# A change to a kernel

A Trainium2 kernel in Tile. Each change is traced through the code before it is run; then its result is given, and at the end why.

## The inputs

From the reference program:

~~~python
D_MODEL = 2048
BATCH = 1
SEQ = 256
DEPTH = 1
DEC_BATCH = 8
DEC_SEQ = 1
PAST_LEN = 2048
PAGE_SIZE = 128
POOL_WINDOWS = (2, 4, 8, 16)
N_POOL_GROUPS = len(POOL_WINDOWS)
POOL_GROUP_DIM = D_MODEL // 8
POOL_DIM = N_POOL_GROUPS * POOL_GROUP_DIM
POOL_BUF = max(POOL_WINDOWS) - 1
GDN_HEAD_DIM = 128
GDN_HEADS = D_MODEL // GDN_HEAD_DIM
GDN_DIM = GDN_HEADS * GDN_HEAD_DIM
QKV_DIM = 3 * GDN_DIM
CONV_WIDTH = 4
CONV_BUF = CONV_WIDTH - 1
CHUNK = 64
D_FF = -(-8 * D_MODEL // (3 * 256)) * 256
PLE_DIM = 256
EPS = 1e-6
POOL_OFF = 0
QKV_OFF = POOL_OFF + POOL_DIM
Z_OFF = QKV_OFF + QKV_DIM
A_OFF = Z_OFF + GDN_DIM
B_OFF = A_OFF + GDN_HEADS
GP_OFF = B_OFF + GDN_HEADS
GG_OFF = GP_OFF + D_MODEL
IN_COLS = GG_OFF + D_MODEL
kernel_name = "pool_gdn_gated_hybrid_step"
_drawn_inputs = setup_inputs
def setup_inputs(seed: int = 0) -> dict:
    key = jax.random.key(seed)
    ks = jax.random.split(key, 24)
    nrm = lambda k, s, sc: jax.random.normal(k, s, jnp.float32) * sc
    L = DEPTH
    u = jax.random.uniform(ks[10], (L, GDN_HEADS), jnp.float32)
    dt = jnp.exp(u * (math.log(0.1) - math.log(1e-3)) + math.log(1e-3))
    return {
        "x_prompt": nrm(ks[0], (BATCH, SEQ, D_MODEL), 1.0),
        "x_sample": nrm(ks[1], (DEC_BATCH, DEC_SEQ, D_MODEL), 1.0),
        "p_prompt": nrm(ks[2], (L, BATCH, SEQ, PLE_DIM), 1.0),
        "p_sample": nrm(ks[3], (L, DEC_BATCH, DEC_SEQ, PLE_DIM), 1.0),
        "state_pool": nrm(ks[4], (L, DEC_BATCH, POOL_BUF, POOL_DIM), 1.0),
        "state_conv": nrm(ks[5], (L, DEC_BATCH, CONV_BUF, QKV_DIM), 1.0),
        "state_ssm": nrm(ks[6], (L, DEC_BATCH, GDN_HEADS, GDN_HEAD_DIM, GDN_HEAD_DIM), 0.1),
        "norm_mix": 1.0 + nrm(ks[7], (L, D_MODEL), 0.02),
        "w_in": nrm(ks[8], (L, D_MODEL, IN_COLS), D_MODEL ** -0.5),
        "pool_w": nrm(ks[9], (L, N_POOL_GROUPS, POOL_GROUP_DIM, POOL_GROUP_DIM), POOL_GROUP_DIM ** -0.5),
        "pool_scale": 1.0 + nrm(ks[11], (L, POOL_DIM), 0.02),
        "conv_w": nrm(ks[12], (L, CONV_WIDTH, QKV_DIM), CONV_WIDTH ** -0.5),
        "a_log": jnp.log(jax.random.uniform(ks[13], (L, GDN_HEADS), jnp.float32, 1.0, 16.0)),
        "dt_bias": dt + jnp.log(-jnp.expm1(-dt)),
        "gdn_norm": 1.0 + nrm(ks[14], (L, GDN_HEAD_DIM), 0.02),
        "w_pool_up": nrm(ks[15], (L, POOL_DIM, D_MODEL), POOL_DIM ** -0.5),
        "w_gdn_up": nrm(ks[16], (L, GDN_DIM, D_MODEL), GDN_DIM ** -0.5),
        "w_o": nrm(ks[17], (L, D_MODEL, D_MODEL), D_MODEL ** -0.5),
        "norm_ffn": 1.0 + nrm(ks[18], (L, D_MODEL), 0.02),
        "w_gate_up": nrm(ks[19], (L, D_MODEL, 2 * D_FF), D_MODEL ** -0.5),
        "w_down": nrm(ks[20], (L, D_FF, D_MODEL), D_FF ** -0.5),
        "w_ple": nrm(ks[21], (L, PLE_DIM, D_MODEL), PLE_DIM ** -0.5),
        "w_ple_gate": nrm(ks[22], (L, D_MODEL, D_MODEL), D_MODEL ** -0.5),
        "norm_final": 1.0 + nrm(ks[23], (D_MODEL,), 0.02),
    }
def setup_inputs(seed=0):
    import zlib
    import numpy as np
    out = dict(_drawn_inputs(seed))
    spreads = {}
    factors = {'pool_scale': 6.626, 'gdn_norm': 8.0, 'norm_ffn': 4.567, 'norm_final': 2.884}
    for name, (base, spread) in spreads.items():
        noise = np.random.default_rng([zlib.crc32(name.encode()), seed]).standard_normal(out[name].shape)
        drawn = base * np.exp(spread * noise) if base else spread * noise
        out[name] = __import__('jax').numpy.asarray(drawn.astype(out[name].dtype))
    for name, factor in factors.items():
        out[name] = (out[name] * factor).astype(out[name].dtype)
    return out
~~~

## The kernel

This version passes the check below. Parts that the changes do not touch are left out, as marked.

~~~python
from contextlib import ExitStack
import concourse.bass as bass
import concourse.tile as tile
from concourse import mybir
from concourse.masks import make_identity
from concourse._compat import with_exitstack
F32 = mybir.dt.float32
F32R = mybir.dt.float32r
AF = mybir.ActivationFunctionType
ALU = mybir.AluOpType
AX = mybir.AxisListType
P = 128
W1, W2, W3 = 6, 3, 7
WA, WB, WC, WD = 4, 5, 6, 2
TP = 256
NS = 8
NT = TP + NS
D = 2048
KT = D // P
H = 16
HD = 128
DFF = 5632
EPS = 1e-6
WIN = (2, 4, 8, 16)
KB = 2
NL = 4
J0 = 1
XC = ((0,256),(256,512),(512,1024),(1024,1536),(1536,2048))
NP = 1
PA = ('DVE', 'Activation', 'Pool')
PINS = [PA, PA, (), (), (), (), (), ()]
GH = 4
def bc(ap, shape):
    return ap.broadcast_to(shape)
class Step:
    def __init__(self, ctx, tc, ins, outs):
        self.ctx, self.tc, self.nc = ctx, tc, tc.nc
        self.i, self.o = ins, outs
        nc = self.nc
        ps = bass.MemoryType.PSUM
        self.cp = ctx.enter_context(tc.tile_pool(name="cp", bufs=1))
        self.big = ctx.enter_context(tc.tile_pool(name="big", bufs=6))
        self.wp = ctx.enter_context(tc.tile_pool(name="wp", bufs=4))
        self.ev = ctx.enter_context(tc.tile_pool(name="ev", bufs=4))
        self.accp = ctx.enter_context(tc.tile_pool(name="accp", bufs=5, space=ps))
        self.psp = ctx.enter_context(tc.tile_pool(name="psp", bufs=3, space=ps))
        self.dp = ctx.enter_context(tc.tile_pool(name="dp", bufs=2, space=bass.MemoryType.DRAM))
# ... lines 48 to 61 left out
    def pin(self, n0):
        ins = self.nc.cur_bb.bb.instructions
        for k in range(n0, len(ins)):
            e = ins[k].engine
            if str(e).split(".")[-1] in self.pins:
                for j in range(k - 1, -1, -1):
                    if ins[j].engine == e:
                        self.tc.add_manual_dep(ins[k], ins[j].name, mybir.DependencyInfo(
                            mybir.DependencyClass.NoSync, mybir.DependencyReason.DATA), reason="order")
                        break
    def step(self, gen):
        n0 = len(self.nc.cur_bb.bb.instructions)
        c = next(gen, None)
        self.pin(n0)
        if c is None:
            return True, 0
        if c > 0:
            self.budget -= c
            return False, 0
        return False, int(-c)
    def tick(self):
        self.budget = min(self.budget + self.rate, 2 * self.rate)
        for lane in list(self.lanes):
            lane[1] -= 1
            if lane[1] > 0:
                continue
            done, lane[1] = self.step(lane[0])
            if done:
                self.lanes.remove(lane)
        if self.post and self.budget > 0:
            cost, fn = self.post.pop(0)
            n0 = len(self.nc.cur_bb.bb.instructions)
            fn()
            self.pin(n0)
            self.budget -= cost
        if self.wait > 0:
            self.wait -= 1
        while self.main and self.budget > 0 and not self.wait:
            done, self.wait = self.step(self.main[0])
            if done:
                self.main.pop(0)
    def lane(self, gen):
        self.lanes.append([gen, 0])
    def drain(self):
        while self.post or self.lanes or self.main:
            self.budget = 1e9
            if self.post:
                self.post.pop(0)[1]()
            for lane in list(self.lanes):
                if self.step(lane[0])[0]:
                    self.lanes.remove(lane)
            if self.main and self.step(self.main[0])[0]:
                self.main.pop(0)
        self.budget, self.wait = 0.0, 0
    def e4(self, name, dt=F32):
        return self.ev.tile([P, 4 * NT], dt, tag="e4", name=self.nm(name))
    def e1(self, name, w=NT):
        return self.ev.tile([P, 16 + NT], F32, tag="e1", name=self.nm(name), bufs=8)[:, :w]
    def nm(self, s):
        self.n += 1
        return f"{s}_{self.n}"
    def B(self, name, dt=F32):
        return self.big.tile([P, KT * NT], dt, tag="B", name=self.nm(name))
    def B3(self, name, dt=F32):
        return self.B(name, dt).rearrange("p (k t) -> p k t", t=NT)
    def L3(self, name):
        return self.late.tile([P, KT, NT], F32R, tag="L", name=self.nm(name), bufs=1)
    def ps(self, name):
        return self.psp.tile([P, 512], F32, tag="ps", name=self.nm(name))
    def add(self, out, a, b, eng=None):
        (eng or self.nc.vector).tensor_tensor(out=out, in0=a, in1=b, op=ALU.add)
    def sub(self, out, a, b, eng=None):
        (eng or self.nc.vector).tensor_tensor(out=out, in0=a, in1=b, op=ALU.subtract)
    def mul(self, out, a, b, eng=None):
        (eng or self.nc.vector).tensor_tensor(out=out, in0=a, in1=b, op=ALU.mult)
    def stt(self, out, a, s, b, op0=ALU.mult, op1=ALU.add):
        self.nc.vector.scalar_tensor_tensor(out=out, in0=a, scalar=s, in1=b, op0=op0, op1=op1)
    def ts(self, out, a, s1, s2=None, op0=ALU.mult, op1=None, eng=None):
        kw = {} if op1 is None else {"op1": op1}
        (eng or self.nc.vector).tensor_scalar(out=out, in0=a, scalar1=s1, scalar2=s2, op0=op0, **kw)
    def act(self, out, a, f, **kw):
        self.nc.scalar.activation(out, a, f, **kw)
    def copy(self, out, a):
        self.nc.scalar.activation(out, a, AF.Copy)
    def scl(self, out, a, s):
        self.nc.scalar.activation(out, a, AF.Identity, scale=s)
    def dma(self, out, in_):
        self.tc.keep_in_program_order(self.nc.sync.dma_start(out, in_))
    def mm(self, out, lhsT, rhs, start=True, stop=True, pin=True):
        ins = self.nc.tensor.matmul(out, lhsT, rhs, start=start, stop=stop)
        if pin:
            self.tc.keep_in_program_order(ins)
    def tr(self, out, in_):
        k = in_.shape[0]
        self.tc.keep_in_program_order(self.nc.tensor.transpose(out=out, in_=in_, identity=self.ident[:k, :k]))
    def split(self, hi, lo, src):
        self.copy(hi, src)
        self.sub(lo, src, hi.bitcast(F32))
    def powr(self, out, in_, e):
        n = in_.shape[1]
        t = self.mhalf if e < 0 else self.phalf
        self.nc.gpsimd.tensor_tensor(out=out, in0=in_, in1=t[: in_.shape[0], :n], op=ALU.pow)
    def stream(self):
        i = self.i
        w_in = i["w_in"][0]
        def cols(src, r0, K, c0, n=512):
            for k in range(0, K, KB):
                yield src, r0 + k, min(KB, K - k), c0, n
        wi = lambda c0: cols(w_in, 0, KT, c0)
        for hg in range(4):
            for part in (1, 0, 2, 3):
                yield from wi(1024 + part * D + hg * 512)
        yield from wi(9248)
        yield from wi(9248 + 512)
        yield from wi(0)
        yield from wi(512)
        yield from wi(9248 + 1024)
        yield from cols(i["pool_w"][0].rearrange("g k n -> (g k) n"), 0, 8, 0, 256)
        for mg in range(4):
            if mg == 3:
                yield from wi(9248 + 1536)
            yield from cols(i["w_pool_up"][0], 0, 8, 512 * mg)
        for mg in range(4):
            yield from wi(11296 + 512 * mg)
            yield from cols(i["w_gdn_up"][0], 0, KT, 512 * mg)
        for mg in range(4):
            yield from cols(i["w_o"][0], 0, KT, 512 * mg)
        for g0, ng in ((0, 4), (4, 4), (8, 3)):
            for g in range(g0, g0 + ng):
                for c0 in (512 * g, DFF + 512 * g):
                    yield from cols(i["w_gate_up"][0], 0, KT, c0)
            for mg in range(4):
                yield from cols(i["w_down"][0], 4 * g0, 4 * ng, 512 * mg)
        for mg in range(4):
            yield from cols(i["w_ple_gate"][0], 0, KT, 512 * mg)
            yield from cols(i["w_ple"][0], 0, 2, 512 * mg)
    def wload(self):
        a = next(self.strm, None)
        if a is None:
            return
        src, k0, nk, c0, n = a
        raw = self.wp.tile([P, KB, 512], F32, tag="wr", name=self.nm("wr"), bufs=3)[:, :nk, :n]
        self.nc.sync.dma_start(raw, src[k0 * P:(k0 + nk) * P, c0:c0 + n].rearrange("(k p) c -> p k c", p=P))
        self.raws.append((raw, nk, n))
    def first(self, n):
        return self.tc.high_priority(offset=n) if n else ExitStack()
    def wsplit(self):
        n0 = len(self.nc.cur_bb.bb.instructions)
        with self.first(self.PW):
            self.wsplit_()
        if self.nsp <= NP:
            self.pin(n0)
        self.LA = min(self.LA + (self.nsp > NL), self.LM)
    def wsplit_(self):
        raw, nk, n = self.raws.pop(0)
        hi = self.wp.tile([P, KB, 512], F32R, tag="wh", name=self.nm("wh"))[:, :nk, :n]
        lo = self.wp.tile([P, KB, 512], F32R, tag="wl", name=self.nm("wl"))[:, :nk, :n]
        self.nsp += 1
        if self.pool_every and self.nsp % self.pool_every == 0:
            self.copy(hi, raw)
            self.sub(lo, raw, hi.bitcast(F32), self.nc.gpsimd)
        else:
            self.split(hi, lo, raw)
        self.pre.append((hi, lo))
    def wblock(self):
        while len(self.pre) < self.LA:
# ... lines 228 to 232 left out
        while len(self.raws) < self.LD:
            n = len(self.raws)
            self.wload()
            if len(self.raws) == n:
                break
        return self.pre.pop(0)
    def gemm(self, K, xh, xl, evac):
        accs = [self.accp.tile([P, 512], F32, tag="acc", name=self.nm("acc"))[:, :NT] for _ in range(4)]
        for k0 in range(0, K, KB):
            nk = min(KB, K - k0)
            wh, wl = self.wblock()
            for m in range(4):
                for kk in range(nk):
                    k = k0 + kk
                    h = wh[:, kk, m * P:(m + 1) * P]
                    l = wl[:, kk, m * P:(m + 1) * P]
                    self.mm(accs[m], h, xh[:, k], start=(k == 0), stop=False, pin=False)
                    self.mm(accs[m], h, xl[:, k], start=False, stop=False, pin=False)
                    self.mm(accs[m], l, xh[:, k], start=False, stop=(k == K - 1), pin=False)
                if k0 + nk == K:
                    with self.first(self.PE_):
                        evac(m, accs[m])
                self.tick()
    def consts(self):
        nc, cp, i = self.nc, self.cp, self.i
        c = lambda shape, name, dt=F32: cp.tile(shape, dt, name=name)
        self.ident = c([P, P], "ident")
        make_identity(nc, self.ident)
        self.ones = c([P, P], "ones")
        nc.vector.memset(self.ones, 1.0)
        self.mhalf = c([P, 64], "mhalf")
        nc.vector.memset(self.mhalf, -0.5)
        self.copy(c([P, 1], "warm"), self.ones[:, 0:1])
    def consts2(self):
        nc, cp, i = self.nc, self.cp, self.i
        c = lambda shape, name, dt=F32: cp.tile(shape, dt, name=name)
# ... lines 269 to 291 left out
    def params_load(self):
        nc, i = self.nc, self.i
        self.nrow = self.cp.tile([16, P], F32, name="nrow")
        self.dma(self.nrow, i["norm_mix"][0].rearrange("(k p) -> k p", p=P))
    def params(self):
        pp = self.ps("prm")
        self.tr(pp[:, :16], self.nrow)
        self.nm_col = self.cp.tile([P, 16], F32, name="nmcol")
        self.nc.vector.tensor_copy(self.nm_col, pp[:, :16])
        self.g_mix = lambda k: self.nm_col[:, k:k + 1]
    def params2(self):
        nc, i = self.nc, self.i
        rows = self.e4("prow")[:41, :P]
        for r, (nm, n) in zip((0, 16, 32, 40), (("norm_ffn", 16), ("norm_final", 16),
                                                ("pool_scale", 8), ("gdn_norm", 1))):
            src = i[nm] if len(i[nm].shape) == 1 else i[nm][0]
            self.dma(rows[r:r + n, :], src.rearrange("(k p) -> k p", p=P))
        yield -8
        pp = self.ps("prm")
        self.tr(pp[:, :41], rows)
        yield -1
        pc = self.cp.tile([P, 41], F32, name="pcol")
        nc.vector.tensor_copy(pc, pp[:, :41])
        self.g_ffn = lambda k: pc[:, k:k + 1]
        self.g_fin = lambda k: pc[:, 16 + k:17 + k]
        self.p_sc = lambda k: pc[:, 32 + k:33 + k]
        self.g_gdn = pc[:, 40:41]
    def conv_load(self):
        nc, i = self.nc, self.i
        self.crow = self.e4("crow")[:96, :2 * P].rearrange("r (j p) -> r j p", j=2)
        for j in range(2):
            self.dma(self.crow[:, j, :], i["conv_w"][0, 2 * j:2 * j + 2].rearrange("i (t p) -> (i t) p", p=P))
    def conv_state(self):
        nc, cp, i, o = self.nc, self.cp, self.i, self.o
# ... lines 326 to 328 left out
        for j in range(2):
            self.tr(cpz[:, j * 96:(j + 1) * 96], self.crow[:, j, :])
        load = lambda r: self.dma(rows[r], st[:, r, :].rearrange("b (t p) -> t b p", p=P))
        rows = [self.e4("crows")[:48, :1024].rearrange("t (b p) -> t b p", b=NS)]
        load(0)
        yield -1
        self.cw = cp.tile([P, 4, 48], F32, name="cw")
        nc.vector.tensor_copy(self.cw.rearrange("p i t -> p (i t)"), cpz[:, :192])
        self.spre = cp.tile([P, 48, NS], F32, name="spre")
        yield -4
        for r in range(3):
            if r < 2:
                rows.append(self.e4("crows")[:48, :1024].rearrange("t (b p) -> t b p", b=NS))
                load(r + 1)
            p = self.ps("cst")[:, :384].rearrange("p (b t) -> p b t", b=NS)
# ... lines 344 to 350 left out
            else:
                tmp = self.e4("cstt")[:, :384].rearrange("p (t b) -> p t b", b=NS)
                self.mul(tmp, pv, w)
                self.add(self.spre, self.spre, tmp)
            if r < 2:
                yield -3
        self.dma(o["conv_s"][0, :, 0:2, :], i["state_conv"][0, :, 1:3, :])
    def load_x(self, between=None):
        nc, i = self.nc, self.i
        x = self.B("x")[:, :2 * D].rearrange("p (b d) -> p b d", b=2)
        xs = [self.e4("xs")[:NS, :1024] for _ in range(2)]
        for n, (c0, c1) in enumerate(XC):
            self.dma(x[:, :, c0:c1], i["x_prompt"][0, :, c0:c1].rearrange("(b p) d -> p b d", p=P))
            if c0 in (0, 1024):
                self.dma(xs[c0 // 1024], i["x_sample"][:, 0, c0:c0 + 1024])
            if between:
                between(n)
        return x, xs
    def xpose(self, x, xs, k):
        t = self.ps("xt")[:, :NT]
        for b in range(2):
            self.tr(t[:, b * P:(b + 1) * P], x[:, b, k * P:(k + 1) * P])
        c = (k % 8) * P
        self.tr(t[:, TP:NT], xs[k // 8][:, c:c + P])
        return t
    def input_norm(self, x, xs):
        nc = self.nc
        ssq = self.cp.tile([P, 3, 4], F32, name="ssq")
        nc.vector.memset(ssq, 0.0)
        self.hh = self.B3("hh", F32R)
        self.hl = self.B3("hl", F32R)
        sqj = self.e4("sqj")
        def tile_(k):
            t = self.xpose(x, xs, k)
            self.scl(self.hh[:, k], t, self.g_mix(k))
            self.stt(self.hl[:, k], t, self.g_mix(k), self.hh[:, k].bitcast(F32), ALU.mult, ALU.subtract)
        def squares(c):
            cs = slice(c * 512, c * 512 + 512)
            self.act(sqj[:, :512], x[:, 0, cs], AF.Square, accum_out=ssq[:, 0, c:c + 1])
            xc = (c % 2) * 512
            self.act(sqj[:NS, :512], xs[c // 2][:, xc:xc + 512], AF.Square, accum_out=ssq[:NS, 2, c:c + 1])
            nc.vector.scalar_tensor_tensor(out=sqj[:, 512:1024], in0=x[:, 1, cs], scalar=1.0, in1=x[:, 1, cs],
                                           op0=ALU.mult, op1=ALU.mult, accum_out=ssq[:, 1, c:c + 1])
        for k in range(2 * J0):
            tile_(k)
        yield -1
        for j in range(J0, 8):
            tile_(2 * j)
            yield -1
            tile_(2 * j + 1)
            yield -1
            if J0 <= j < J0 + 4:
                squares(j - J0)
            if j == 5:
                r = self.cp.tile([P, 3], F32, name="rin")
                nc.vector.tensor_reduce(r, ssq, axis=AX.X, op=ALU.add)
                self.ts(r, r, 1.0 / D, EPS, ALU.mult, ALU.add)
                self.powr(r, r, -0.5)
            if j == 6:
                p = self.spread_rows(r)
            yield -1
            if j == 6:
                self.rx = self.cp.tile([P, NT], F32, name="rx")
                self.copy(self.rx, p)
            yield -1
    def spread_rows(self, r):
        p = self.ps("rb")[:, :NT]
        for b in range(3):
            n = P if b < 2 else NS
            self.mm(p[:, b * P:b * P + n], r[:n, b:b + 1].broadcast_to([n, P]), self.ident[:n, :n])
        return p
    def decays(self):
        nc, cp, i = self.nc, self.cp, self.i
        pool = self.gw
        wv = lambda t: t[:, :KT * 32].rearrange("p (k c) -> p k c", k=KT)
        wab = wv(self.e4("wab"))
        self.dma(wab, i["w_in"][0, :, 9216:9248].rearrange("(k p) c -> p k c", p=P))
        alog = pool.tile([P, H], F32, name="alog", bufs=1)
        dtb = pool.tile([P, H], F32, name="dtb", bufs=1)
        self.dma(alog, i["a_log"][0:1, :].broadcast_to([P, H]))
        self.dma(dtb, i["dt_bias"][0:1, :].broadcast_to([P, H]))
        yield -5
        wabh, wabl = wv(self.e4("wabh", F32R)), wv(self.e4("wabl", F32R))
        self.split(wabh, wabl, wab)
        yield -2
        pa = self.ps("ab")[:32, :NT]
        for k in range(KT):
            self.mm(pa, wabh[:, k], self.hh[:, k], start=(k == 0), stop=False)
            self.mm(pa, wabh[:, k], self.hl[:, k], start=False, stop=False)
            self.mm(pa, wabl[:, k], self.hh[:, k], start=False, stop=(k == KT - 1))
            if k % 4 == 3:
                yield 0.3
        abf = self.e1("abf")[:32]
        self.mul(abf, pa, self.rx[:32])
        ab = pool.tile([P, 3, 32], F32, name="ab", bufs=1)
# ... lines 446 to 455 left out
        t = lambda n: pool.tile([P, 3, H], F32, name=n, bufs=1)
        self.beta = cp.tile([P, 3, H], F32, name="beta")
# ... lines 458 to 466 left out
        yield -2
        self.ts(s, e, 2.0, None, ALU.add)
        nc.vector.reciprocal(s, s)
        self.mul(s, s, e)
        self.mul(s2, s, s)
        self.ts(eb, eb, 1.0, None, ALU.add)
        nc.vector.reciprocal(self.beta, eb)
        self.ts(pl, s2, 1.0 / 17, 1.0 / 15, ALU.mult, ALU.add)
        yield 0.6
        for d in (13, 11, 9, 7, 5, 3, 1):
            self.mul(pl, pl, s2)
            self.ts(pl, pl, 1.0 / d, None, ALU.add)
            if d in (9, 3):
                yield 0.6
# ... lines 481 to 486 left out
        g2 = g[:, 0:2, :].rearrange("p b h -> p (b h)")
        for a, m in enumerate((self.tri, self.mst, self.ones)):
            self.mm(gp[:, a, :], m, g2)
        egs = pool.tile([NS, H], F32, name="egs", bufs=1)
        self.act(egs, g[:NS, 2, :], AF.Exp)
        yield -1
        ngc = pool.tile([P, 32], F32, name="ngc", bufs=1)
        self.ts(ngc, gp[:, 0], -1.0)
        g3 = pool.tile([P, 3, 32], F32, name="g3", bufs=1)
        rest = pool.tile([P, 32], F32, name="grest", bufs=1)
# ... lines 497 to 500 left out
        self.eg = cp.tile([P, 3, 2, H], F32, name="eg")
        self.act(self.eg.rearrange("p a b h -> p a (b h)"), gp, AF.Exp)
        self.negc = cp.tile([P, H], F32, name="negc")
        dg = self.e4("dgm")[:NS, :2 * H * NS].rearrange("p (a h b) -> p a h b", a=2, h=H)
        idb = self.ident[:NS, :NS].unsqueeze(1).broadcast_to([NS, H, NS])
        self.mul(dg[:, 0], idb, egs.unsqueeze(2).broadcast_to([NS, H, NS]))
        yield -1
        gt = self.ps("gt")[:96, :P]
        self.tr(gt, g3.rearrange("p a c -> p (a c)"))
        self.ts(self.negc, self.eg[:, 0, 1, :], -1.0)
        yield -1
        gcT = pool.tile([96, P], F32, name="gcT", bufs=1)
        self.copy(gcT, gt)
        self.mul(dg[:, 1], idb, self.beta[:NS, 2, :].unsqueeze(2).broadcast_to([NS, H, NS]))
        self.dm = self.B("dm")[:, :H * TP].rearrange("p (h b c) -> p h b c", h=H, b=2)
        def mask(q):
            rm = self.e4("gm", F32R)[:96, :512].rearrange("p (j t) -> p j t", j=4)
            c = (q % 2) * H + (q // 2) * 4
            self.mul(rm, gcT.unsqueeze(1).broadcast_to([96, 4, P]),
                     self.dmask[:, c:c + 4].unsqueeze(2).broadcast_to([96, 4, P]), nc.gpsimd)
            return rm
# ... lines 522 to 527 left out
        self.sc = cp.tile([P, 2, H, NS], F32, name="scb")
# ... lines 529 to 542 left out
    def qkv(self, part, hg, dst):
        nc, o = self.nc, self.o
        c0 = part * D + hg * 512
        tl = self.ev.tile([P, 44], F32, tag="tl", name=self.nm("tl"), bufs=2)
        tlv = lambda a, n: tl[:, a:a + 4 * n].rearrange("p (t m) -> p m t", m=4)
        def evac(m, ps):
            j = part * KT + hg * 4 + m
            y = dst[:, m]
            w = lambda r: self.cw[:, r, j:j + 1]
            u = self.e1("u")
            self.mul(u, ps, self.rx)
            tap = lambda r: self.stt(y[:, 3 - r:TP], u[:, 0:TP - 3 + r], w(r), y[:, 3 - r:TP])
            def a():
                nc.gpsimd.tensor_copy(tlv(0, 3)[:, m], u[:, 253:TP])
                nc.gpsimd.tensor_copy(tlv(12, 8)[:, m], u[:, TP:NT])
                self.scl(y, u, w(3))
            def b():
                tap(2)
                self.add(y[:, TP:NT], y[:, TP:NT], self.spre[:, j, :], nc.gpsimd)
            def c():
                tap(1)
                tap(0)
            def d():
                self.act(y, y, AF.Silu)
                if m == 3:
                    self.ready.add((part, hg))
            self.post += [(0.1, a), (0.4, b), (0.8, c), (0.1, d)]
        self.gemm(KT, self.hh, self.hl, evac)
        def tail():
            while self.post:
                yield -1
            yield -2
            tp = self.ps("tlp")[:44, :P]
            self.tr(tp, tl)
            yield -1
            ts = self.ev.tile([44, P], F32, tag="tls", name=self.nm("tls"), bufs=2)
            self.copy(ts, tp)
            yield -3
            rows = lambda ap: ap.rearrange("t (m c) -> t m c", m=4)
            self.dma(rows(o["conv_p"][0, 0, :, c0:c0 + 512]), ts[0:12, :])
            self.dma(rows(o["conv_s"][0, :, 2, c0:c0 + 512]), ts[12:44, :])
        self.lane(tail())
    def gdn(self, hg, q, k, v):
# ... lines 586 to 596 left out
        V = cut(t2, 0, 2).rearrange("p (h b c) -> p h b c", h=GH, b=2)
        u = cut(t2, 2, 2).rearrange("p (h b c) -> p h b c", h=GH, b=2)
        X = cut(t2, 4, 1).rearrange("p (a c) -> p a c", c=64)
# ... lines 600 to 604 left out
        small = lambda n, sh: gw.tile(sh, F32, tag=n, name=self.nm(n), bufs=2)
        so = small("so", [P, 2, 2, GH])
        junk = gw.tile([P, P], F32, tag="junk", name=self.nm("junk"), bufs=1)
        def four_t(src, g):
            pt = self.ps("kv").rearrange("p (h b c) -> p h b c", h=2, b=2)
            for hh in range(2):
                for b in range(2):
                    self.tr(pt[:, hh, b], src[:, 2 * g + hh, col(b)])
            return pt
# ... lines 614 to 638 left out
        def prods(h):
            pp = self.ps("pp").rearrange("p (b a c) -> p b a c", b=2, a=2)
            for b in range(2):
                self.mm(pp[:, b, 0], k[:, h, col(b)], k[:, h, col(b)])
                self.mm(pp[:, b, 1], k[:, h, col(b)], q[:, h, col(b)])
            return pp
# ... lines 645 to 655 left out
        A = dm.rearrange("p h b c -> p (h b) c")
# ... lines 657 to 670 left out
        scr = self.dp.tile([4, G8, 32, 32], F32, tag="scr", name=self.nm("scr"))
# ... lines 672 to 695 left out
        scr2 = self.dp.tile([8, 4, 4, G8, 32], F32, tag="scr2", name=self.nm("scr2"))
# ... lines 697 to 707 left out
        for e in (0, 2):
            E, O = sl(e, 32), sl(e + 1, 32)
# ... lines 710 to 712 left out
        for e in (0, 2):
            O = sl(e + 1, 32)
            nc.vector.tensor_copy(X[O, :, 0:32], px[O, :, 0:32])
        yield -2
        py = self.ps("py").rearrange("p (a c) -> p a c", c=64)
        for e in (0, 2):
            E, O = sl(e, 32), sl(e + 1, 32)
# ... lines 720 to 724 left out
        for e in (0, 2):
            E, O = sl(e, 32), sl(e + 1, 32)
# ... lines 727 to 737 left out
        py = self.ps("py").rearrange("p (a c) -> p a c", c=64)
# ... lines 739 to 816 left out
    def bcol(self, out, col):
        self.mm(out, col.broadcast_to([P, P]), self.ident)
    def gdn_sample(self, pool):
        nc, o = self.nc, self.o
        n32 = GH * NS
        HN = H * NS
        fl = lambda t: t.rearrange("p h b -> p (h b)")
        big = lambda n: pool.tile([P, HN], F32, name=n)
        small = lambda n, sh: pool.tile(sh, F32, tag=n, name=self.nm(n), bufs=2)
        kf, qf, vf = (fl(self.qkv_s[:, a]) for a in range(3))
        g8 = lambda t: t.rearrange("p (s j) -> p s j", j=4)
        kq = pool.tile([P, 4, 144], F32, name="kq")
        nc.gpsimd.memset(kq, 0.0)
        def spread(hg):
            for a, t in enumerate((kf, qf)):
                nc.gpsimd.tensor_copy(kq[:, :, 8 * a:8 * a + 120:17].rearrange("p j s -> p s j"),
                                      g8(t[:, hg * n32:(hg + 1) * n32]))
# ... lines 834 to 845 left out
        s3 = pool.tile([P, 3], F32, name="s3")
# ... lines 847 to 849 left out
        S = {}
        def load(hg, h):
            S[hg, h] = pool.tile([P, NS, HD], F32, tag="S", name=self.nm("S"), bufs=4)
            self.dma(S[hg, h], self.i["state_ssm"][0, :, hg * GH + h].rearrange("b d e -> d b e"))
        order = list(range(GH - 1, -1, -1))
        def swap(hg, h):
            yield -2
            self.dma(o["ssm_s"][0, :, hg * GH + h].rearrange("b d e -> d b e"), S.pop((hg, h)))
            if hg < 3:
                yield -3
                load(hg + 1, h)
# ... lines 861 to 889 left out
        ks = pool.tile([96, 4, P], F32R, name="ks")
        self.copy(ks, ksp[:96])
        kqp = [None]
        def kqmm(hg, h):
            while (hg, h) not in S:
                yield -1
            if h == order[0]:
                kqp[0] = self.ps("kqp")
            for sl in (2 * h + 1, 2 * h):
                wd = 32 if sl == 7 else 16
                for j in range(4):
                    nc.tensor.matmul(kqp[0][32 * j:32 * j + wd, :P], kq[:, j, 16 * sl:16 * sl + wd],
                                     S[hg, h][:, 4 * (sl % 2) + j, :], start=(sl == 7), stop=(sl == 0),
                                     tile_position=(0, 32 * j))
# ... lines 904 to 907 left out
        for hg in range(4):
            cs = slice(hg * n32, (hg + 1) * n32)
            kqs = pool.tile([P, P], F32, tag="kqs", name=self.nm("kqs"), bufs=1)
# ... lines 911 to 930 left out
            vs = pool.tile([96, P], F32, tag="vs", name=self.nm("vs"), bufs=1)
# ... lines 932 to 937 left out
            def mask(h, c):
                self.mul(rm[:, 4 * c:4 * c + 4], vs.unsqueeze(1).broadcast_to([96, 4, HD]),
                         self.dmask[:, h * NS + 4 * c:h * NS + 4 * c + 4].unsqueeze(2).broadcast_to([96, 4, HD]),
                         nc.gpsimd)
# ... lines 942 to 979 left out
    def zgate(self, g):
        def evac(m, ps):
            h = 4 * g + m
            self.mul(self.go[:, h], ps, self.rx)
            self.act(self.go[:, h], self.go[:, h], AF.Silu)
        self.gemm(KT, self.hh, self.hl, evac)
    def split_o(self):
        for j in range(KT):
            self.split(self.gh[:, j], self.gl[:, j], self.go[:, j])
            yield 0.35
    def pool_state(self):
        nc, i, o = self.nc, self.i, self.o
        rows = self.e4("sprow")[:120, :1024]
        self.dma(rows, i["state_pool"][0].rearrange("b r c -> (b r) c"))
        self.dma(o["pool_s"][0, :, 0:14, :], i["state_pool"][0, :, 1:15, :])
        yield -8
        pre = self.cp.tile([P, 8, NS], F32, name="ppre")
# ... lines 997 to 1007 left out
    def mixer(self):
# ... lines 1009 to 1016 left out
        for a in range(2):
            tl = self.ev.tile([P, 92], F32, tag="ptl", name=self.nm("ptl"), bufs=1)
            def evac(m, ps, tl=tl, a=a):
                j = 4 * a + m
                w = WIN[j // 2]
                up = self.e1("up", 16 + NT)
                nc.gpsimd.memset(up[:, 0:16], 0.0)
                self.mul(up[:, 16:], ps, self.rx)
                box = {}
                def p0():
                    tlv = lambda a0, n: tl[:, a0:a0 + 4 * n].rearrange("p (t m) -> p m t", m=4)
                    nc.gpsimd.tensor_copy(tlv(0, 15)[:, m], up[:, 16 + 241:16 + TP])
                    nc.gpsimd.tensor_copy(tlv(60, 8)[:, m], up[:, 16 + TP:])
                    src, sh = up, 1
                    while sh < w:
                        dst = self.e1("sw", 16 + TP)
                        lo = 2 * sh - 1
                        self.add(dst[:, lo:], src[:, lo:16 + TP], src[:, lo - sh:16 + TP - sh])
                        src, sh = dst, 2 * sh
                    box["s"] = src[:, 16:16 + TP]
                def p1():
                    s, u = box["s"], up[:, 16:]
                    d = box["d"] = self.e1("dd")
                    self.stt(d[:, w - 1:TP], s[:, w - 1:], 1.0 / w, u[:, w - 1:TP], ALU.mult, ALU.subtract)
                    self.mul(d[:, 0:w - 1], s[:, 0:w - 1], self.inv[:, 0:w - 1])
                    self.sub(d[:, 0:w - 1], d[:, 0:w - 1], u[:, 0:w - 1])
                    self.add(d[:, TP:], pre[:, j], u[:, TP:NT])
                    self.stt(d[:, TP:], d[:, TP:], 1.0 / w, u[:, TP:NT], ALU.mult, ALU.subtract)
                def p2():
                    self.split(dh[:, j], dl[:, j], box["d"])
                n = {2: 1, 4: 2, 8: 3, 16: 4}[w]
                self.post += [(0.35 * n, p0), (0.75, p1), (0.35, p2)]
            self.gemm(KT, self.hh, self.hl, evac)
            def tail(tl=tl, a=a):
                while self.post:
# ... lines 1052 to 1056 left out
                ts = self.ev.tile([92, P], F32, tag="pts", name=self.nm("pts"), bufs=1)
                self.copy(ts, tp)
                yield -3
                cs = slice(512 * a, 512 * a + 512)
                rows = lambda ap: ap.rearrange("t (m c) -> t m c", m=4)
                self.dma(rows(o["pool_p"][0, 0, :, cs]), ts[0:60, :])
                self.dma(rows(o["pool_s"][0, :, 14, cs]), ts[60:92, :])
            self.lane(tail())
        def mix():
            for g in range(4):
                whp, wl = self.wblock()
                for m in range(2):
                    acc = self.accp.tile([P, 512], F32, tag="acc", name=self.nm("pacc"))[:, :NT]
                    for k in range(2):
                        j = 2 * g + k
                        hs = whp[:, k, m * P:(m + 1) * P]
                        ls = wl[:, k, m * P:(m + 1) * P]
                        self.mm(acc, hs, dh[:, j], start=(k == 0), stop=False)
                        self.mm(acc, hs, dl[:, j], start=False, stop=False)
                        self.mm(acc, ls, dh[:, j], start=False, stop=(k == 1))
                    jo = 2 * g + m
                    self.scl(self.ph[:, jo], acc, self.p_sc(jo))
                    self.stt(self.pl[:, jo], acc, self.p_sc(jo), self.ph[:, jo].bitcast(F32), ALU.mult, ALU.subtract)
                    self.tick()
        return mix
    def gate(self):
        sg = self.e4("sg").rearrange("p (m t) -> p m t", m=4)
        def evac(m, ps):
            self.mul(sg[:, m], ps, self.rx)
            self.act(sg[:, m], sg[:, m], AF.Sigmoid)
        self.gemm(KT, self.hh, self.hl, evac)
        return sg
    def merge_pool(self, mg):
        sg = self.pend[mg] if mg < 3 else self.gate()
        def evac(m, ps):
            self.mul(self.m1[:, 4 * mg + m], ps, sg[:, m])
        self.gemm(8, self.ph, self.pl, evac)
    def merge_gdn(self, mg):
        sg = self.gate()
        if mg == 3:
            self.main += [self.p_rows(), self.resid()]
        def evac(m, ps):
            j = 4 * mg + m
            mj = self.m1[:, j]
            self.mul(sg[:, m], ps, sg[:, m])
            def a():
                self.add(mj, mj, sg[:, m])
                self.split(self.mh[:, j], self.ml[:, j], mj)
            self.post.append((0.7, a))
        self.gemm(KT, self.gh, self.gl, evac)
    def resid(self):
        x, xs = self.load_x()
        self.x = self.B3("resid")
        yield -16
        for k in range(KT):
            t = self.xpose(x, xs, k)
            yield -1
            self.copy(self.x[:, k], t)
    def out_proj(self):
        nc = self.nc
        self.xh = self.B3("xnh", F32R)
        self.xl = self.B3("xnl", F32R)
        self.ss = self.late.tile([P, NT], F32, tag="ss", name=self.nm("ss"), bufs=1)
        for mg in range(4):
            def evac(m, ps):
                j = 4 * mg + m
                xj = self.x[:, j]
                self.add(xj, ps, xj)
                def a():
                    self.scl(self.xh[:, j], xj, self.g_ffn(j))
                    self.stt(self.xl[:, j], xj, self.g_ffn(j), self.xh[:, j].bitcast(F32), ALU.mult, ALU.subtract)
                    self.sumsq(j, xj, nc.gpsimd)
                self.post.append((0.4, a))
            self.gemm(KT, self.mh, self.ml, evac)
    def sumsq(self, j, xj, eng):
        if j == 0:
            self.act(self.ss, xj, AF.Square)
        else:
            t = self.e1("sst")
            self.act(t, xj, AF.Square)
            self.add(self.ss, self.ss, t, eng)
    def rcol(self):
        nc = self.nc
        p = self.ps("rc")[:, :3]
        r = self.late.tile([P, 3], F32, tag="rcol", name=self.nm("rcol"), bufs=1)
# ... lines 1142 to 1145 left out
        yield -1
        self.ts(r[:, 0:2], p[:, 0:2], 1.0 / D, EPS, ALU.mult, ALU.add)
        self.ts(r[:NS, 2:3], p[:NS, 2:3], 1.0 / D, EPS, ALU.mult, ALU.add)
        self.powr(r, r, -0.5)
        self.r = r
    def rbcast(self):
        yield -5
        yield from self.rcol()
        yield -3
        p = self.spread_rows(self.r)
        yield -1
        self.rb = self.late.tile([P, NT], F32, tag="rb", name=self.nm("rb"), bufs=1)
        self.copy(self.rb, p)
    def ffn(self):
        nc = self.nc
        self.lane(self.rbcast())
        for g0, ng in ((0, 4), (4, 4), (8, 3)):
            hh = self.B3("hidh", F32R)
            hl = self.L3("hidl") if g0 == 4 else self.B3("hidl", F32R)
            for g in range(g0, g0 + ng):
                gs = self.e4("gs").rearrange("p (m t) -> p m t", m=4)
                def evg(m, ps, gs=gs):
                    self.mul(gs[:, m], ps, self.rb)
                    def a():
                        self.act(gs[:, m], gs[:, m], AF.Silu)
                        self.mul(gs[:, m], gs[:, m], self.rb, nc.gpsimd)
                    self.post.append((0.1, a))
                def evu(m, ps, gs=gs, g=g, hh=hh, hl=hl):
                    j = 4 * (g - g0) + m
                    t = gs[:, m]
                    self.mul(t, ps, t)
                    self.post.append((0.35, lambda: self.split(hh[:, j], hl[:, j], t)))
                self.gemm(KT, self.xh, self.xl, evg)
                self.gemm(KT, self.xh, self.xl, evu)
            last = g0 + ng == 11
            if last:
                self.yh = self.B3("x2h", F32R)
                self.yl = self.B3("x2l", F32R)
            for mg in range(4):
                def evd(m, ps):
                    j = 4 * mg + m
                    self.add(self.x[:, j], ps, self.x[:, j])
                    if last:
                        self.post.append((0.35, lambda: self.split(self.yh[:, j], self.yl[:, j], self.x[:, j])))
                self.gemm(4 * ng, hh, hl, evd)
    def p_rows(self):
        nc, i = self.nc, self.i
        pr = self.e4("prompt_p")[:, :512].rearrange("p (b d) -> p b d", b=2)
        self.dma(pr, i["p_prompt"][0, 0].rearrange("(b p) d -> p b d", p=P))
        psm = self.e1("sample_p", 256)[:NS]
        self.dma(psm, i["p_sample"][0, :, 0, :])
        yield -6
        self.pth = self.late.tile([P, 2, NT], F32R, name="pth")
        self.ptl = self.late.tile([P, 2, NT], F32R, name="ptl2")
        for k in range(2):
            t = self.ps("pt")[:, :NT]
            for b in range(2):
                self.tr(t[:, b * P:(b + 1) * P], pr[:, b, k * P:(k + 1) * P])
            self.tr(t[:, TP:NT], psm[:, k * P:(k + 1) * P])
            yield -1
            self.split(self.pth[:, k], self.ptl[:, k], t)
    def ple(self):
        nc, o = self.nc, self.o
        y = self.B("ytok")[:, :2 * D].rearrange("p (b d) -> p b d", b=2)
        ys = [self.e4("ys")[:NS, :1024] for _ in range(2)]
        self.ss = self.late.tile([P, NT], F32, tag="ss", name=self.nm("ss"), bufs=1)
        def out(j, g):
# ... lines 1213 to 1229 left out
            else:
                self.copy(yj, pv)
            self.copy(ys[j // 8][:, (j % 8) * P:(j % 8 + 1) * P], pt[:NS, TP:TP + P])
        last = []
        for mg in range(4):
            sg = self.e4("sgp").rearrange("p (m t) -> p m t", m=4)
            def evg(m, ps):
                self.act(sg[:, m], ps, AF.Sigmoid)
            def evp(m, ps):
                self.mul(sg[:, m], ps, sg[:, m])
                if mg == 3:
                    xj = self.x[:, 12 + m]
                    self.add(xj, xj, sg[:, m])
                    if m < 2:
                        self.sumsq(12 + m, xj, nc.gpsimd)
                    else:
                        last.append(self.e1("sst"))
                        if m == 3:
                            self.mul(last[-1], xj, xj)
                        else:
                            self.act(last[-1], xj, AF.Square)
                self.main.append(out(4 * mg + m, sg[:, m]))
            self.gemm(KT, self.yh, self.yl, evg)
            self.gemm(2, self.pth, self.ptl, evp)
        r = self.late.tile([P, 3], F32, tag="rcol", name=self.nm("rcol"), bufs=1)
        nc.vector.memset(r, 1.0)
        nb = (P, P, NS)
        rc = [self.accp.tile([P, 512], F32, tag="acc", name=self.nm("acc")) for _ in range(3)]
        for t in [self.ss] + last:
            for b in range(3):
                self.mm(rc[b][:nb[b], 0:1], t[:, b * P:b * P + nb[b]], self.ones[:, 0:1],
                        start=(t is self.ss), stop=(t is last[-1]))
        for b in range(3):
            self.ts(r[:nb[b], b:b + 1], rc[b][:nb[b], 0:1], 1.0 / D, EPS, ALU.mult, ALU.add)
        self.powr(r, r, -0.5)
        self.drain()
        for c in range(4):
            cs = slice(c * 512, (c + 1) * 512)
            for b in range(2):
                if b:
                    self.scl(y[:, b, cs], y[:, b, cs], r[:, b:b + 1])
                else:
                    self.ts(y[:, b, cs], y[:, b, cs], r[:, b:b + 1])
                self.dma(o["y_p"][0, b * P:(b + 1) * P, cs], y[:, b, cs])
        for c in range(2):
            self.ts(ys[c], ys[c], r[:NS, 2:3])
            self.dma(o["y_s"][:, 0, c * 1024:(c + 1) * 1024], ys[c])
    def run(self):
        tc = self.tc
        self.params_load()
        x, xs = self.load_x(lambda c: self.wload() if c < 3 else None)
        self.conv_load()
        self.consts()
        self.params()
        self.consts2()
        start = self.input_norm(x, xs)
        next(start)
        self.lane(start)
        self.lane(self.conv_state())
        self.go = self.B3("go")
        self.qkv_s = self.cp.tile([P, 3, H, NS], F32, name="qkv_s")
        with tc.tile_pool(name="gw", bufs=2) as gw:
            self.gw = gw
            for hg in range(4):
                q = gw.tile([P, 4, NT], F32, tag="q", name=self.nm("q"), bufs=2)
                k = gw.tile([P, 4, NT], F32, tag="k", name=self.nm("k"), bufs=2)
                v = gw.tile([P, 4, NT], F32, tag="v", name=self.nm("v"), bufs=1)
                self.qkv(1, hg, k)
                if hg == 0:
                    self.lane(self.decays())
                    self.main += [self.params2(), self.pool_state()]
                self.pins = PINS[1 + hg]
                self.qkv(0, hg, q)
                self.qkv(2, hg, v)
                self.main.append(self.gdn(hg, q, k, v))
                self.zgate(hg)
            self.pend = [self.gate(), self.gate()]
            self.drain()
        with tc.tile_pool(name="sm", bufs=1) as sm:
            self.main.append(self.gdn_sample(sm))
            self.pins = PINS[5]
            mix = self.mixer()
            self.pend.append(self.gate())
            mix()
            self.m1 = self.B3("m1")
            for mg in range(4):
                self.merge_pool(mg)
            self.drain()
        self.late = self.ctx.enter_context(tc.tile_pool(name="late", bufs=1))
        self.gh = self.B3("gh", F32R)
        self.gl = self.B3("gl", F32R)
        self.pins = PINS[6]
        self.main.append(self.split_o())
        self.mh = self.B3("mh", F32R)
        self.ml = self.L3("ml")
        for mg in range(4):
            self.merge_gdn(mg)
        self.drain()
        self.rate = 1.0
        self.pins = PINS[7]
        self.out_proj()
        self.ffn()
        self.ple()
_INS = ['x_prompt', 'x_sample', 'p_prompt', 'p_sample', 'state_pool', 'state_conv', 'state_ssm',
        'norm_mix', 'w_in', 'pool_w', 'pool_scale', 'conv_w', 'a_log', 'dt_bias', 'gdn_norm',
        'w_pool_up', 'w_gdn_up', 'w_o', 'norm_ffn', 'w_gate_up', 'w_down', 'w_ple', 'w_ple_gate',
        'norm_final']
_OUTS = [('y_p', (1, 256, 2048)), ('y_s', (8, 1, 2048)),
         ('pool_p', (1, 1, 15, 1024)), ('conv_p', (1, 1, 3, 6144)), ('ssm_p', (1, 1, 16, 128, 128)),
         ('pool_s', (1, 8, 15, 1024)), ('conv_s', (1, 8, 3, 6144)), ('ssm_s', (1, 8, 16, 128, 128))]
@with_exitstack
def kernel_body(ctx: ExitStack, tc: tile.TileContext, ins, outs):
    Step(ctx, tc, ins, outs).run()
def kernel(**inputs):
    import numpy as _np
    import concourse.bacc as _bacc
    import concourse.tile as _tile
    from concourse import mybir as _mybir
    from concourse.bass_utils import run_bass_kernel_spmd as _run
    nc = _bacc.Bacc("TRN2", target_bir_lowering=False, num_devices=1)
    arrays, ins, outs = {}, {}, {}
    for name in _INS:
        a = _np.ascontiguousarray(inputs[name])
        arrays[f"in_{name}_dram"] = a
        ins[name] = nc.dram_tensor(f"in_{name}_dram", a.shape, _mybir.dt.from_np(a.dtype), kind="ExternalInput").ap()
    for i, (name, shape) in enumerate(_OUTS):
        outs[name] = nc.dram_tensor(f"out_{i}_dram", shape, F32, kind="ExternalOutput").ap()
    with _tile.TileContext(nc) as tc:
        kernel_body(tc, ins, outs)
    r = _run(nc, [arrays], core_ids=[0])
    return tuple(r.results[0][f"out_{i}_dram"] for i in range(len(_OUTS)))
~~~

## The check

Each version is built for the chip and then run in the instruction-level simulator with its race detector on. The run must end, and the outputs must be finite and agree with the reference within bounds. A version can fail by a data race, a semaphore race, a deadlock, NaN or inf, wrong values, a read of memory that it has not written, or a refusal by the build. The simulator fills memory that was never written with NaN and refuses most reads of bytes that still belong to an earlier tile. Tile gives a tile its slot at its first write; tiles of one tag take their slots in the order in which the code first writes them, while other ready work may be reordered; a deadlock over slots is found when the kernel is built.

## Change 1, to the kernel above

~~~diff
--- before.py
+++ after.py
@@ -23,7 +23,8 @@
 EPS = 1e-6
 WIN = (2, 4, 8, 16)
 KB = 2
-NL = 4
+JS = 2
+NL = 5
 J0 = 1
 XC = ((0,256),(256,512),(512,1024),(1024,1536),(1536,2048))
 NP = 1
@@ -173,16 +174,18 @@
                 yield from wi(1024 + part * D + hg * 512)
         yield from wi(9248)
         yield from wi(9248 + 512)
+        yield from wi(9248 + 1024)
         yield from wi(0)
         yield from wi(512)
-        yield from wi(9248 + 1024)
+        yield from wi(11296)
         yield from cols(i["pool_w"][0].rearrange("g k n -> (g k) n"), 0, 8, 0, 256)
         for mg in range(4):
             if mg == 3:
                 yield from wi(9248 + 1536)
             yield from cols(i["w_pool_up"][0], 0, 8, 512 * mg)
+        for mg in range(1, 4):
+            yield from wi(11296 + 512 * mg)
         for mg in range(4):
-            yield from wi(11296 + 512 * mg)
             yield from cols(i["w_gdn_up"][0], 0, KT, 512 * mg)
         for mg in range(4):
             yield from cols(i["w_o"][0], 0, KT, 512 * mg)
@@ -380,10 +383,17 @@
         self.hh = self.B3("hh", F32R)
         self.hl = self.B3("hl", F32R)
         sqj = self.e4("sqj")
+        xt = self.B3("xT")
+        self.xd = self.dp.tile([4, P, 4, NT], F32, tag="xd", name="xd", bufs=1)
+        def keep(k, t):
+            self.copy(xt[:, k], t)
+            if k % 4 == 3:
+                self.dma(self.xd[k // 4], xt[:, k - 3:k + 1])
         def tile_(k):
             t = self.xpose(x, xs, k)
             self.scl(self.hh[:, k], t, self.g_mix(k))
             self.stt(self.hl[:, k], t, self.g_mix(k), self.hh[:, k].bitcast(F32), ALU.mult, ALU.subtract)
+            return t
         def squares(c):
             cs = slice(c * 512, c * 512 + 512)
             self.act(sqj[:, :512], x[:, 0, cs], AF.Square, accum_out=ssq[:, 0, c:c + 1])
@@ -391,14 +401,15 @@
             self.act(sqj[:NS, :512], xs[c // 2][:, xc:xc + 512], AF.Square, accum_out=ssq[:NS, 2, c:c + 1])
             nc.vector.scalar_tensor_tensor(out=sqj[:, 512:1024], in0=x[:, 1, cs], scalar=1.0, in1=x[:, 1, cs],
                                            op0=ALU.mult, op1=ALU.mult, accum_out=ssq[:, 1, c:c + 1])
-        for k in range(2 * J0):
-            tile_(k)
-        yield -1
+        ts = [tile_(k) for k in range(2 * J0)]
+        yield -1
+        for k, t in enumerate(ts):
+            keep(k, t)
         for j in range(J0, 8):
-            tile_(2 * j)
-            yield -1
-            tile_(2 * j + 1)
-            yield -1
+            for k in (2 * j, 2 * j + 1):
+                t = tile_(k)
+                yield -1
+                keep(k, t)
             if J0 <= j < J0 + 4:
                 squares(j - J0)
             if j == 5:
@@ -408,11 +419,13 @@
                 self.powr(r, r, -0.5)
             if j == 6:
                 p = self.spread_rows(r)
-            yield -1
+            if j > JS:
+                yield -1
             if j == 6:
                 self.rx = self.cp.tile([P, NT], F32, name="rx")
                 self.copy(self.rx, p)
-            yield -1
+            if j > JS:
+                yield -1
     def spread_rows(self, r):
         p = self.ps("rb")[:, :NT]
         for b in range(3):
@@ -1079,8 +1092,9 @@
                     self.stt(self.pl[:, jo], acc, self.p_sc(jo), self.ph[:, jo].bitcast(F32), ALU.mult, ALU.subtract)
                     self.tick()
         return mix
-    def gate(self):
-        sg = self.e4("sg").rearrange("p (m t) -> p m t", m=4)
+    def gate(self, sg=None):
+        if sg is None:
+            sg = self.e4("sg").rearrange("p (m t) -> p m t", m=4)
         def evac(m, ps):
             self.mul(sg[:, m], ps, self.rx)
             self.act(sg[:, m], sg[:, m], AF.Sigmoid)
@@ -1092,26 +1106,23 @@
             self.mul(self.m1[:, 4 * mg + m], ps, sg[:, m])
         self.gemm(8, self.ph, self.pl, evac)
     def merge_gdn(self, mg):
-        sg = self.gate()
         if mg == 3:
             self.main += [self.p_rows(), self.resid()]
         def evac(m, ps):
             j = 4 * mg + m
             mj = self.m1[:, j]
-            self.mul(sg[:, m], ps, sg[:, m])
+            sg = self.gg[:, j]
+            self.mul(sg, ps, sg)
             def a():
-                self.add(mj, mj, sg[:, m])
+                self.add(mj, mj, sg)
                 self.split(self.mh[:, j], self.ml[:, j], mj)
             self.post.append((0.7, a))
         self.gemm(KT, self.gh, self.gl, evac)
     def resid(self):
-        x, xs = self.load_x()
         self.x = self.B3("resid")
-        yield -16
-        for k in range(KT):
-            t = self.xpose(x, xs, k)
-            yield -1
-            self.copy(self.x[:, k], t)
+        for a in range(4):
+            self.dma(self.x[:, 4 * a:4 * a + 4], self.xd[a])
+            yield -4
     def out_proj(self):
         nc = self.nc
         self.xh = self.B3("xnh", F32R)
@@ -1303,17 +1314,21 @@
                 self.qkv(2, hg, v)
                 self.main.append(self.gdn(hg, q, k, v))
                 self.zgate(hg)
-            self.pend = [self.gate(), self.gate()]
+            self.pend = [self.gate() for _ in range(3)]
             self.drain()
         with tc.tile_pool(name="sm", bufs=1) as sm:
             self.main.append(self.gdn_sample(sm))
             self.pins = PINS[5]
             mix = self.mixer()
-            self.pend.append(self.gate())
+            self.gg = self.B3("gg")
+            gg = lambda mg: self.gate(self.gg[:, 4 * mg:4 * mg + 4])
+            gg(0)
             mix()
             self.m1 = self.B3("m1")
             for mg in range(4):
                 self.merge_pool(mg)
+            for mg in range(1, 4):
+                gg(mg)
             self.drain()
         self.late = self.ctx.enter_context(tc.tile_pool(name="late", bufs=1))
         self.gh = self.B3("gh", F32R)
~~~

### Trace

1. The diff in order.
- Constants: `JS = 2` is new; `NL` goes from 4 to 5, the threshold after which `LA` grows.
- `stream`: gate block 9248+1024 moves ahead of `wi(0)`. Block 11296 moves ahead of `pool_w`. Blocks 11296+512..1536 now precede all of `w_gdn_up`.
- `input_norm`: new tag-B tile `xT` and DRAM tile `xd` [4,128,4,264]. `keep` copies the PSUM transpose into `xT` and stores every fourth one. Yields are thinned for j<=2.
- `gate`: takes an optional destination.
- `merge_gdn`: no longer calls `gate()`; it reads `self.gg`.
- `resid`: four DMAs from `xd` replace load and transposes.
- `run`: three pending gates (tag e4) before the drain, `gg` (tag B), and gates 1 to 3 after `merge_pool`.

2. Do the weight blocks still match their consumers? The code consumes three `pend` gates, two mixer gemms, `gg(0)`, four pool_w blocks, `merge_pool` 0 to 3 with a gate at 3, `gg(1..3)`, then `merge_gdn` 0 to 3. The stream yields 9248, 9760, 10272, then 0, 512, 11296, `pool_w`, `w_pool_up` with 10784 before its last, 11808, 12320, 12832, then `w_gdn_up`. They agree. `NL` changes only when `LA` grows; the body of `wblock` is partly left out.

3. Are hidden tiles emitted before the first gemm reads them? `next(start)` emits tiles 0 and 1. Block 0 of the gemm gives four ticks. Tick 1: `keep(0)`, `keep(1)`, tile 2. Tick 2: `keep(2)`, tile 3. Tick 3: `keep(3)` with the store of `xd[0]`, squares(0), then tile 4, since j=1 skips its yields. Tick 4: tile 5. Block 1 reads 2 and 3, already emitted. For j=3 tiles 6 and 7 fall in ticks 5 and 6, and block 3 starts after tick 12. Tiles 14 and 15 fall in ticks 21 and 22, block 7 after tick 28. `rx` is emitted at tick 20, ahead of the first evacuation. This generator is safely ahead.

4. Does holding `t` over a yield exhaust the three `ps` slots? Tiles 0 and 1 are held at the first yield, and both `keep` copies come before tile 2 in tick 1. After that one `t` is held at a time. The visible `conv_state` lines transpose into `cpz` and copy it out one step later, which leaves a slot. The copy is ScalarE reading PSUM and writing fp32 SBUF, which the Trainium skill's PSUM page permits.

5. Is `xd` written before it is read? `keep` stores `xT[:, k-3:k+1]`, shape [128,4,264], at k=3, 7, 11, 15 into `xd[0..3]`. `resid` loads `xd[a]` into `self.x[:, 4a:4a+4]`, the same shape and dtype. The Trainium skill's DMA page says queue order does not order a dependent DMA, so a completion wait is needed; `xd` is a Tile tile, whose write and read are tracked, and that supplies the wait.

6. Tag B has six slots. Early: `x`, `hh`, `hl`, `xT`, `go`, `dm`, six; `x` and `xT` end with the norm. Late, visible: `hh`, `hl`, `go`, `gg`, `m1`, plus whatever `mixer` allocates for `dh`, `dl`, `ph`, `pl`, on left-out lines. Eight columns of 264 for each of the four could fit two B tiles, so that total cannot be settled. Three held e4 gates during `gdn(3)` also meet left-out lines. Neither is counted as a fault.

7. Removing `sg = self.gate()` from `merge_gdn` also removes the 16-row-tile gemm between `self.main.append(self.split_o())` and the first read of `gh`. Did anything depend on that gemm? `split_o` is a generator: `self.split(self.gh[:, j], self.gl[:, j], self.go[:, j])` followed by `yield 0.35`. Appending it emits nothing; only `tick` or `drain` advances it. The gate gemm used to give 8 x 4 = 32 ticks before `w_gdn_up` was consumed.

8. The new order, by hand. `self.drain()` ends with `self.budget, self.wait = 0.0, 0` and an empty `main`. Then `gh` and `gl` are created, `split_o` is appended, `mh` and `ml` are created, and `merge_gdn(0)` runs. With mg=0 the `if mg == 3` branch is skipped. `self.gemm(KT, self.gh, self.gl, evac)` takes four `acc` tiles, calls `wblock`, and at k0=0, m=0, kk=0 emits `self.mm(accs[0], h, gh[:, 0], start=True...)`, then `gl[:, 0]`; kk=1 reads `gh[:, 1]`. Only after these six matmuls comes the first `self.tick()`, the first visible place where `split_o` can start.

9. Could some other line write `gh` first? `gh` and `gl` are fresh `B3` tiles, and the only printed writer is `split_o`. The `main.append` sits after the drain, so that drain does not run it; the next drain is after all four `merge_gdn` calls. The printed head of `wblock` is a loop filling `pre`; five of its lines are left out, but its printed purpose is loading and splitting weights.

10. Could Tile hold the matmul until the later write? Tile records dependencies in the order instructions are traced. A read traced before the write gives a write-after-read edge, so the split would wait for the matmul instead. The first matmuls therefore consume the tile before any writer. A middle trip, block 4, needs j=8 and 9 after 16 ticks, depending on `rate`, set on left-out lines; later output groups find all 16 written. The first block is wrong whatever the rate.

11. Remaining places. `resid` is drained before `out_proj`, so `self.x` is complete. `gg` column groups 0 to 3 are written in full before the drain that precedes `merge_gdn`. `mh` is written by posts drained before `out_proj`.

12. Weighing. The certain fault is the read of `gh`/`gl` by the first `w_gdn_up` matmuls ahead of `split_o`; it holds on every schedule because trace order fixes it. The B and e4 pressure is only possible. The bytes read have no writer under that name, and physically are stale from an earlier B tile. The expected failure is a read of memory not written or still another tile's, with a build refusal over the missing slot as the lesser alternative.

Verdict before the run: it reads memory that it has not written, or goes out of bounds (chance of passing: 4 in 100).

### Result

The version read memory that it had not written, or went out of bounds.

~~~text
RuntimeError: Attempt to read data for sbuf tensor gh_1271_10336 (id: 992) accessed memory that's potentially conflicting with
  - pob_852_7267 (line 125, id: 668)
~~~

## Trying a fix

Step 8 found this fault. `gh_1271_10336` (id 992) is the `gh` tile read too early; `pob_852_7267` (line 125, id 668) is likely the tag-B tile whose bytes it reads. A repair must emit every `split_o` step before `merge_gdn(0)`.

~~~diff
--- before.py
+++ after.py
@@ -1336,4 +1336,5 @@
         self.pins = PINS[6]
         self.main.append(self.split_o())
+        self.drain()
         self.mh = self.B3("mh", F32R)
         self.ml = self.L3("ml")
~~~

The added drain emits all sixteen splits of `go`, so each read of `gh` and `gl` follows its write in trace order. Tag B then holds `go`, `gg`, `m1`, `gh`, `gl` and `mh`, six in all, and `resid` can take the slot of `go` once the splits end. The remaining risk is a hidden ordering or value fault after this point, which the earlier run did not reach; it seems small. Chance of passing: 87 in 100.

The patched version passed the check.

The run confirms that the added `self.drain()` cures the read; the patched version was not run on a chip. The cause's "must emit every `split_o` step" is too strong: the first matmuls need columns 0 and 1, and later blocks need only their own pair in time. The patch gives up the interleaving of the splits with gemm ticks in the trace. A plain loop over `self.split_o()` in place of the append would serve as well.

## Why change 1 failed

The deciding rule is Tile's: a read traced before its write gets no wait for that write.

Before the change, the `sg = self.gate()` at the head of `merge_gdn` protected these lines. Its gemm of 8 blocks times 4 ticks could run `split_o` first.

The outputs of a chip would be wrong too (not run): the matmuls would multiply leftover bytes in `gh`.

The trace in hindsight. The forecast was right, and for the true cause. Steps 7, 8 and 10 decided it, and they hold. Step 1's "stores every fourth one" is loose: all sixteen columns are stored, four at a time, as step 5 says.

Step 12's "stale from an earlier B tile" was inferred; the message supports it. Step 9 rested partly on the left-out lines of `wblock`, and step 4 on `cpz`, whose allocation is not printed. Step 10's "later output groups find all 16 written" rests on `rate`, whose value there is not printed; the fault in the first block does not depend on it. Step 6's B and e4 doubts are settled for the build, since the failing version reached the simulator. The patched version keeps `xT`, `xd`, the three pending gates and the whole of `gg`, so those also stand under the simulator.

To carry over. When a change moves or removes calls that advance a lazily run generator, check that each read of what it writes is still emitted after the write; here the ticks before the first read fell from 32 to none.
